# A change to a kernel

A Trainium2 kernel in Tile for eight cores. Each change is traced through the code before it is run; then its result is given, and at the end why.

## The inputs

From the reference program:

~~~python
D_MODEL = 1024
BATCH = 1
SEQ = 256
DEPTH = 2
N_HEADS = 8
HEAD_DIM = 64
V_HEAD_DIM = 2 * HEAD_DIM
ATTN_QK_W = N_HEADS * 2 * HEAD_DIM
ATTN_V_W = N_HEADS * V_HEAD_DIM
Q_BLOCK = 128
CONV_W = 1024
CONV_K = 3
NUM_BUCKETS = 32
MAX_DISTANCE = 128
FF_DENSE = 2816
N_EXPERTS = 8
TOP_K = 2
FF_EXPERT = 3584
RMS_EPS = 1e-6
IN_W = 2 * ATTN_QK_W + ATTN_V_W + 3 * CONV_W + 2 * D_MODEL
N_DENSE_LAYERS = (DEPTH + 1) // 2
N_MOE_LAYERS = DEPTH // 2
kernel_name = "hybrid_diffattn_shortconv_moe_trunk"
_drawn_inputs = setup_float32
def setup_float32(seed: int = 0) -> dict:
    key = jax.random.key(0)
    ks = jax.random.split(key, 17)
    f32 = jnp.float32
    nrm = lambda k, shape, s: (jax.random.normal(k, shape, f32) * s)
    x = jax.random.normal(ks[0], (BATCH, SEQ, D_MODEL), f32)
    rel_bias = nrm(ks[1], (NUM_BUCKETS, N_HEADS), 0.5)
    mix_norm_g = 1.0 + nrm(ks[2], (DEPTH, D_MODEL), 0.02)
    w_in = nrm(ks[3], (DEPTH, D_MODEL, IN_W), D_MODEL ** -0.5)
    lam_qk = nrm(ks[4], (DEPTH, 4, HEAD_DIM), 0.1)
    subln_g = 1.0 + nrm(ks[5], (DEPTH, V_HEAD_DIM), 0.02)
    conv_w = nrm(ks[6], (DEPTH, CONV_K, CONV_W), CONV_K ** -0.5)
    w_o_attn = nrm(ks[7], (DEPTH, ATTN_V_W, D_MODEL), ATTN_V_W ** -0.5)
    w_o_conv = nrm(ks[8], (DEPTH, CONV_W, D_MODEL), CONV_W ** -0.5)
    w_o = nrm(ks[9], (DEPTH, D_MODEL, D_MODEL), D_MODEL ** -0.5)
    ffn_norm_g = 1.0 + nrm(ks[10], (DEPTH, D_MODEL), 0.02)
    dense_w_gate_up = nrm(ks[11], (N_DENSE_LAYERS, D_MODEL, 2 * FF_DENSE), D_MODEL ** -0.5)
    dense_w_down = nrm(ks[12], (N_DENSE_LAYERS, FF_DENSE, D_MODEL), FF_DENSE ** -0.5)
    router_w = nrm(ks[13], (N_MOE_LAYERS, D_MODEL, N_EXPERTS), D_MODEL ** -0.5)
    expert_w_gate_up = nrm(ks[14], (N_MOE_LAYERS, N_EXPERTS, D_MODEL, 2 * FF_EXPERT), D_MODEL ** -0.5)
    expert_w_down = nrm(ks[15], (N_MOE_LAYERS, N_EXPERTS, FF_EXPERT, D_MODEL), FF_EXPERT ** -0.5)
    final_norm_g = 1.0 + nrm(ks[16], (D_MODEL,), 0.02)
    return {"x": x, "rel_bias": rel_bias, "mix_norm_g": mix_norm_g, "w_in": w_in,
            "lam_qk": lam_qk, "subln_g": subln_g, "conv_w": conv_w,
            "w_o_attn": w_o_attn, "w_o_conv": w_o_conv, "w_o": w_o,
            "ffn_norm_g": ffn_norm_g, "dense_w_gate_up": dense_w_gate_up,
            "dense_w_down": dense_w_down, "router_w": router_w,
            "expert_w_gate_up": expert_w_gate_up, "expert_w_down": expert_w_down,
            "final_norm_g": final_norm_g}
def setup_float32(seed=0):
    import zlib
    import numpy as np
    out = dict(_drawn_inputs(seed))
    spreads = {}
    factors = {}
    for name, (base, spread) in spreads.items():
        noise = np.random.default_rng([zlib.crc32(name.encode()), seed]).standard_normal(out[name].shape)
        drawn = base * np.exp(spread * noise) if base else spread * noise
        out[name] = __import__('jax').numpy.asarray(drawn.astype(out[name].dtype))
    for name, factor in factors.items():
        out[name] = (out[name] * factor).astype(out[name].dtype)
    return out
def setup_inputs():
    return {k: jnp.asarray(v).astype(jnp.bfloat16) for k, v in setup_float32(0).items()}
~~~

## The kernel

This version passes the check below. Parts that the changes do not touch are left out, as marked.

~~~python
import math
import numpy as np
import ml_dtypes
import concourse.bass as bass
import concourse.tile as tile
from concourse import mybir
BF = mybir.dt.bfloat16
F32 = mybir.dt.float32
H = mybir.dt.float16
I32 = mybir.dt.int32
U32 = mybir.dt.uint32
ALU = mybir.AluOpType
ACT = mybir.ActivationFunctionType
AX = mybir.AxisListType
CORES = ("core_a", "core_b", "hbm")
GROUPS = [list(range(8))]
EPS = 1e-6
FFD = 352
NCH = 14
CAP = 96
OUTSTANDING = 3
NRING = 48
# ... lines 23 to 35 left out
def _bucket(d):
    me = 16
    if d < me:
        return d
    v = np.log(np.float32(d) / np.float32(me)) / np.float32(math.log(128 / me)) * np.float32(32 - me)
    return min(me + int(np.int32(v)), 31)
def _consts():
    oh = np.zeros((33, 384), np.float32)
    for j in range(384):
        d = 255 - j
        if d >= 0:
            oh[_bucket(d), j] = 8.0
        else:
            oh[32, j] = -1e30
    return oh.astype(ml_dtypes.bfloat16)
def kernel(tc, ins, outs):
    nc = tc.nc
    out = outs[0]
    V, S, P, T = nc.vector, nc.scalar, nc.gpsimd, nc.tensor
# ... lines 55 to 59 left out
    with es:
# ... lines 61 to 63 left out
        wk = es.enter_context(tc.sbuf_pool(name="wk", bufs=1))
        acc = es.enter_context(tc.psum_pool(name="acc", bufs=4))
        aux = es.enter_context(tc.psum_pool(name="aux", bufs=3))
        dum = es.enter_context(tc.psum_pool(name="dum", bufs=1))
        dp = es.enter_context(tc.tile_pool(name="dp", bufs=1, space=bass.MemoryType.DRAM))
        hist = []
        queue = []
        def sync_dep(a, b, why):
            tc.add_manual_dep(a.ins, b.ins.name, mybir.DependencyInfo(
                mybir.DependencyClass.Sync, mybir.DependencyReason.DATA), reason=why)
        def bulk(o, i, depth=None, gate=None):
            ins_ = nc.sync.dma_start(o, i)
            depth = depth or (5 if len(hist) < 18 else OUTSTANDING)
            if len(hist) >= depth:
                sync_dep(ins_, hist[-depth], "bounded load queue")
            if gate is not None:
                sync_dep(ins_, gate, "loads after the exchange")
            hist.append(ins_)
            return ins_
        def pull(n, gate=None, depth=3):
            for _ in range(min(n, len(queue))):
                queue.pop(0)(depth, gate)
                gate = None
                if n > 4:
                    depth = 5
        def pk(ap):
            return ap.rearrange("(p k) c -> p k c", k=8)
        def rsq(o, i, scale):
            S.activation(o, i, ACT.Ln, scale=scale, bias=epst[:i.shape[0]])
            S.activation(o, o, ACT.Exp, scale=-0.5)
        def wtile():
            return ring.tile([128, 1024], BF, name="wt", tag="wt")
        def pin():
            last = {}
            for i in list(nc.cur_bb.bb.instructions):
                if getattr(i, 'engine', None) not in (mybir.EngineType.PE, mybir.EngineType.DVE, mybir.EngineType.Activation, mybir.EngineType.SP):
                    continue
                p = last.get(i.engine)
                if p is not None:
                    tc.add_manual_dep(i, p.name, mybir.DependencyInfo(
                        mybir.DependencyClass.NoSync, mybir.DependencyReason.DATA), reason="program order")
                last[i.engine] = i
        wsrc = cp.tile([128, 512], H, name="wsrc")
        V.memset(wsrc[:], 0.5)
        epst = cp.tile([128, 1], F32, name="epst")
        V.memset(epst[:], EPS)
        wps = dum.tile([128, 512], F32, name="wps")
        def warm(n):
            for _ in range(n):
                T.matmul(wps[:], lhsT=wsrc[:, 0:128], rhs=wsrc[:], start=True, stop=True)
        warm(4)
        xt = cp.tile([128, 2, 1024], BF, name="xt")
        xsrc = ins["x"][0].rearrange("(h p) d -> p h d", p=128)
        gsm = cp.tile([128, 4, 8], BF, name="gsm")
        cst = cp.tile([128, 384], H, name="cst")
        pid_v = V.partition_id()
        iof = cp.tile([128, 137], F32, name="iof")
        identf = cp.tile([128, 128], F32, name="identf")
# ... lines 122 to 126 left out
        identb = cp.tile([128, 128], BF, name="identb")
        nc.sync.dma_start(identb[:], idb[:, :])
        nc.sync.dma_start(gsm[:, 0, :], ins["mix_norm_g"][0].rearrange("(p k) -> p k", k=8))
        ident, ones, utri = cst[:, 0:128], cst[:, 128:256], cst[:, 256:384]
        S.preload_act_table_set("natural_log_exp_and_others")
        rb = cp.tile([33, 1], BF, name="rb")
        V.memset(rb[:], 1.0)
        S.dma_start(rb[0:32, :], ins["rel_bias"][:, :])
        oh = cp.tile([33, 384], BF, name="oh")
        S.dma_start(oh[:], ohd[:, :])
        onesf = cp.tile([128, 128], F32, name="onesf")
        V.memset(onesf[:], 1.0)
        lqb = cp.tile([1, 2, 4, 64], BF, name="lqb")
        sm8 = cp.tile([8, 128], BF, name="sm8")
        w_in = {}
        def load_win(l):
            src = pk(ins["w_in"][l])
            for k in range(8):
                def one(depth=None, gate=None, k=k):
                    t = wtile()
                    bulk(t[:], src[:, k, :], depth, gate)
                    w_in[l, k] = t
# ... lines 149 to 159 left out
                else:
                    queue.append(one)
        wo = {}
        def load_wo(l):
            for nm in ("w_o_conv", "w_o_attn", "w_o"):
                def one(depth=None, gate=None, nm=nm):
                    t = wtile()
                    t3 = t[:].rearrange("p (k c) -> p k c", k=8)
                    bulk(t3, pk(ins[nm][l]), depth, gate)
                    wo[nm, l] = t3
                queue.append(one)
        load_win(0)
        pid_sp = nc.sync.partition_id()
        gsrc = pk(ins["dense_w_gate_up"][0]).rearrange("p k (t c) -> p k t c", t=2)
        wgu = []
        for k in range(8):
            t = wtile()
            t3 = t[:, 0:2 * FFD].rearrange("p (t c) -> p t c", t=2)
            bulk(t3, gsrc[:, k, :, bass.ds(pid_sp * FFD, FFD)])
            wgu.append(t3)
        xr = cp.tile([128, 2, 128], BF, name="xr")
        load_wo(0)
        wdn = []
        dsrc = ins["dense_w_down"][0]
        for j in range(3):
            def one(depth=None, gate=None, j=j, n=min(128, FFD - 128 * j)):
                t = wtile()
                bulk(t[:n, :], dsrc[128 * j:128 * j + n, :], depth, gate)
                wdn.append(t)
            queue.append(one)
        gfr = cp.tile([1, 128], BF, name="gfr")
        nc.sync.dma_start(gfr[:], ins["final_norm_g"][:].unsqueeze(0))
        wrt = cp.tile([128, 8, 8], BF, name="wrt")
# ... lines 193 to 198 left out
        def load_gu(lst, off, c, hf, depth=None, gate=None):
            t = wtile()
            t3 = t[:].rearrange("p (k c) -> p k c", k=4)
            bulk(t3, egu[:, 4 * hf:4 * hf + 4, off + 256 * c:off + 256 * c + 256], depth, gate)
            lst[c][hf] = t3
        def load_dn(lst, c, hf, depth=None, gate=None):
            t = wtile()
            bulk(t[:], edn[c][:, hf, :], depth, gate)
            lst[c][hf] = t
        def queue_gu(c, wg, wu):
            for hf in range(2):
                for lst, off in ((wg, 0), (wu, 3584)):
                    queue.append(lambda depth=None, gate=None, a=(lst, off, c, hf): load_gu(*a, depth, gate))
        def queue_dn(c, wd):
            for hf in range(2):
                queue.append(lambda depth=None, gate=None, a=(wd, c, hf): load_dn(*a, depth, gate))
        for c in range(NCH + 2):
            if c < NCH:
# ... lines 217 to 220 left out
        rbb = cp.tile([33, 128], BF, name="rbb")
        bps = aux.tile([128, 512], F32, name="bps", tag="aux")
        brow = cp.tile([128, 384], BF, name="brow")
        bdr = dp.tile([128, 384], BF, name="bdr")
        bias = cp.tile([128, 256], BF, name="bias")
        skew = bdr[:, :].flatten()[127:127 + 128 * 383].rearrange("(p c) -> p c", c=383)[:, 0:256]
        g32 = cp.tile([128, 4, 8], F32, name="g32")
        V.tensor_copy(g32[:, 0, :], gsm[:, 0, :])
        xT, xss = [], []
        def x_in(h):
            ps = aux.tile([128, 8, 128], BF, name="xtp", tag="aux")
# ... lines 232 to 234 left out
            t = wk.tile([128, 8, 128], H, name=f"xa{h}", tag=f"xa{h}")
            V.tensor_tensor(t[:, 0:4, :], ps[:, 0:4, :],
                            g32[:, 0, 0:4].unsqueeze(2).to_broadcast([128, 4, 128]), ALU.mult)
            xT.append(t)
            ss = wk.tile([128, 1], F32, name=f"xss{h}")
            jk = wk.tile([128, 1024], H, name="xsq", tag="sq0")
            S.activation(jk[:], xt[:, h, :], ACT.Square, accum_out=ss[:])
            xss.append(ss)
            for k in range(4, 8):
                S.activation(t[:, k, :], ps[:, k, :], ACT.Copy, scale=g32[:, 0, k:k + 1])
# ... lines 245 to 247 left out
        def rb_(name, shape):
            return cp.tile(shape, H, name=name)
# ... lines 250 to 252 left out
        mr = [rb_(f"mr{h}", [128, 8, 128]) for h in range(2)]
        pr = [rb_(f"pr{h}", [128, 8, 128]) for h in range(2)]
        fr = [cp.tile([128, 8, 66], F32, name=f"fr{h}") for h in range(2)]
        tinyr = cp.tile([128, 8, 1], F32, name="tinyr")
        x1r = [[rb_(f"x1r{i}{h}", [128, 8, 128]) for h in range(2)] for i in range(2)]
        yr = x1r[1][0]
        shared = [t[:] for t in (*zr, *cr, *ar, *mr, *pr, *fr, tinyr, *x1r[0], *x1r[1])]
        NSEM = 30
        cc = es.enter_context(tc.collective(replica_groups=GROUPS, shared_outs=shared, sems=NSEM))
        semi = [0]
        def xchg(dst, src, pat, a2a=False, **kw):
            s = cc.sems[semi[0]]
            semi[0] += 1
            if a2a:
                inc = cc.remote_dma_broadcast_einops(dst, src, remote_sem=s, rearrange=pat, **kw)
            else:
                inc = cc.remote_dma_broadcast_einops(dst, src, remote_sem=s, repeat=pat, **kw)
            cc.wait_inc(s, inc, acquire=[dst])
        A2A = "R p S f -> S p R f"
        REMAP = "R (a b) f -> S (R a) b f"
        def sig(o, e):
            S.activation(e, e, ACT.Ln, bias=1.0)
            S.activation(o, e, ACT.Exp, scale=-1.0)
        def sq_of(xa, h):
            sq = wk.tile([128, 8, 128], H, name="sq", tag=f"sq{h}")
            V.tensor_tensor(sq[:], xa[:], xa[:], ALU.mult)
            V.tensor_tensor(sq[:, 0:4, :], sq[:, 0:4, :], sq[:, 4:8, :], ALU.add)
            return sq
        def rs_of(sq, h):
            ps = aux.tile([128, 128], F32, name="ssp", tag="aux")
            for k in range(4):
                T.matmul(ps[:], lhsT=ones, rhs=sq[:, k, :], start=(k == 0), stop=(k == 3))
            r = wk.tile([128, 128], F32, name="rs", tag=f"rs{h}")
            rsq(r[:], ps[:], 1.0 / 1024)
            return r
        qz = []
        for h in range(2):
            t = cp.tile([128, 2, 128], H, name=f"qz{h}")
            P.memset(t[:], 0.0)
            qz.append(t)
        def z_mm(pss, l, xa, h, k, m, first):
            T.matmul(pss[m // 4][:, m % 4, :], lhsT=w_in[l, k][:, m * 128:(m + 1) * 128], rhs=xa[h][:, k, :],
                     start=first, stop=(k == 7), skip_group_check=True)
        def z_out(pss, r, h, n=0):
            zs = wk.tile([128, 8, 128], H, name=f"zs{h}", tag=f"zs{h}")
            for i in range(2):
                g = V.tensor_tensor(zs[:, 4 * i:4 * i + 4, :], pss[i][:], r[:].unsqueeze(1).to_broadcast([128, 4, 128]), ALU.mult)
            xchg(zr[h][:], zs[:], A2A, a2a=True)
            pull(n, g)
        st = {}
        def conv(l, h, E):
            conv_a(l, h, E)
            conv_b(l, h, E)
        def conv_a(l, h, E):
            z = zr[h]
            u = wk.tile([128, 130], F32, name=f"u{h}", tag=f"u{h}")
            if h == 0:
                E.memset(u[:, 0:2], 0.0)
            else:
                E.tensor_copy(u[:, 0:2], st["u0"][:, 128:130])
            E.tensor_tensor(u[:, 2:130], z[:, 3, :], z[:, 5, :], ALU.mult)
            st[f"u{h}"] = u
            y = wk.tile([128, 128], F32, name=f"cy{h}", tag=f"cy{h}")
            st["cy", h] = y
            E.tensor_scalar(y[:], u[:, 2:130], smf[:, 3 * l + 2:3 * l + 3], None, ALU.mult)
        def conv_b(l, h, E):
            z, u, y = zr[h], st[f"u{h}"], st["cy", h]
            for t in (1, 0):
                wt = smf[:, 3 * l + t:3 * l + t + 1]
                if E is V:
                    V.scalar_tensor_tensor(y[:], u[:, t:t + 128], wt, y[:], ALU.mult, ALU.add)
                else:
                    y1 = wk.tile([128, 128], F32, name=f"cz{h}", tag=f"cz{h}{t}")
                    E.tensor_scalar(y1[:], u[:, t:t + 128], wt, None, ALU.mult)
                    E.tensor_tensor(y[:], y[:], y1[:], ALU.add)
            cs = wk.tile([128, 128], H, name=f"cs{h}", tag=f"cs{h}")
            g = E.tensor_tensor(cs[:], y[:], z[:, 4, :], ALU.mult)
            xchg(cr[h][:], cs[:], REMAP, sizes={"b": 8})
            pull(((0, 2), (0, 0))[l][h], g)
        def gates(h):
            g = wk.tile([128, 2, 128], F32, name=f"tg{h}", tag=f"tg{h}")
            S.activation(g[:], zr[h][:, 6:8, :], ACT.Exp, scale=-1.0)
            sig(g[:], g[:])
            st[f"tg{h}"] = g
        def vt(h):
            ps = aux.tile([128, 128], H, name="vps", tag="aux")
            T.transpose(ps[:], zr[h][:, 2, :], ident)
            v = wk.tile([128, 128], H, name=f"v{h}", tag=f"v{h}")
            S.activation(v[:], ps[:], ACT.Copy)
            st[f"v{h}"] = v
        def at1q(l, h):
            for m in range(2):
                V.tensor_copy(qz[h][64 * m:64 * m + 64, m, :], zr[h][64 * m:64 * m + 64, 0, :])
        def at1(l, h):
            nk = 128 * (h + 1)
            sp = acc.tile([128, 2, 256], F32, name="sp", tag="acc")
            for m in range(2):
                T.matmul(sp[:, m, :nk], lhsT=ident, rhs=bias[:, 256 - nk:256], start=(m == 0), stop=False, skip_group_check=True)
            for m in range(2):
                for kb in range(h + 1):
                    T.matmul(sp[:, m, kb * 128:(kb + 1) * 128], lhsT=qz[h][:, m, :],
                             rhs=zr[kb][:, 1, :], start=False, stop=True, skip_group_check=True)
            st["sp", h] = sp
        def at1n(h):
            nk = 128 * (h + 1)
            sp = st["sp", h]
            nmx = wk.tile([128, 2], F32, name="nmx", tag=f"nmx{h}")
            V.tensor_reduce(nmx[:], sp[:, :, :nk], AX.X, ALU.max)
            V.tensor_scalar(nmx[:], nmx[:], -0.125, None, ALU.mult)
            st["nmx", h] = nmx
        def at2(l, h):
            nk = 128 * (h + 1)
            sp, nmx = st["sp", h], st["nmx", h]
            pe = wk.tile([128, 2, 256], F32, name="pe", tag=f"pe{h}")
            sm = wk.tile([128, 2], F32, name="sm", tag=f"sm{h}")
            for m in (1, 0):
                S.activation(pe[:, m, :nk], sp[:, m, :nk], ACT.Exp, bias=nmx[:, m:m + 1], scale=0.125, accum_out=sm[:, m:m + 1])
            st["pe", h], st["sm", h] = pe, sm
        def at3w(l, h):
            nk = 128 * (h + 1)
            pe, sm = st["pe", h], st["sm", h]
            rc = wk.tile([128, 2], F32, name="rc", tag=f"rc{h}")
            V.reciprocal(rc[:, 1:2], sm[:, 1:2])
            V.scalar_tensor_tensor(rc[:, 0:1], rc[:, 1:2], nlam[:, l:l + 1], sm[:, 0:1], ALU.mult, ALU.mult)
            w = wk.tile([128, 256], H, name="wd", tag=f"wd{h}")
            V.scalar_tensor_tensor(w[:, :nk], pe[:, 1, :nk], rc[:, 0:1], pe[:, 0, :nk], ALU.mult, ALU.add)
            e0 = wk.tile([128, 1], F32, name="e0", tag=f"e0{h}")
            V.scalar_tensor_tensor(e0[:], sm[:, 0:1], 128 * EPS, sm[:, 0:1], ALU.mult, ALU.mult)
            st["w", h], st["e0", h] = w, e0
        def at3(l, h, nw=0):
            w = st["w", h]
            dg = wk.tile([128, 128], H, name="dg", tag=f"dg{h}")
            V.tensor_scalar(dg[:], ident, st["e0", h][:], None, ALU.mult)
            st["dg", h] = dg
            wtp = aux.tile([128, 2, 128], H, name="wtp", tag="aux")
            for kb in range(h + 1):
                T.transpose(wtp[:, kb, :], w[:, kb * 128:(kb + 1) * 128], ident)
            warm(nw)
            wT = wk.tile([128, 2, 128], H, name="wT", tag=f"wT{h}")
            V.tensor_copy(wT[:, :h + 1, :], wtp[:, :h + 1, :])
            op = acc.tile([128, 2, 128], F32, name="op", tag="acc")
            for kb in range(h + 1):
                T.matmul(op[:, 0, :], lhsT=st[f"v{kb}"][:], rhs=wT[:, kb, :], start=(kb == 0), stop=(kb == h))
            osq = wk.tile([128, 128], H, name="osq", tag=f"osq{h}")
            S.activation(osq[:], op[:, 0, :], ACT.Square)
            st["op", h], st["dg", h], st["osq", h] = op, dg, osq
        def oss(h, nw=0):
            ps = aux.tile([128, 128], F32, name="oss", tag="aux")
            T.matmul(ps[:], lhsT=ones, rhs=st["dg", h][:], start=True, stop=False)
            warm(nw)
            T.matmul(ps[:], lhsT=ones, rhs=st["osq", h][:], start=False, stop=True)
            orr = wk.tile([128, 128], F32, name="orr", tag=f"orr{h}")
            S.activation(orr[:], ps[:], ACT.Ln, scale=1.0 / 128)
            S.activation(orr[:], orr[:], ACT.Exp, scale=-0.5)
            st["orr", h] = orr
        def at4(l, h):
            op, orr = st["op", h], st["orr", h]
            a = wk.tile([128, 128], H, name=f"a{h}", tag=f"a{h}")
            g = V.scalar_tensor_tensor(a[:], op[:, 0, :], smf[:, 6 + l:7 + l], orr[:], ALU.mult, ALU.mult)
            xchg(ar[h][:], a[:], REMAP, sizes={"b": 8})
            pull(((0, 0), (3, 0))[l][h], g)
        def oconv_mm(l, h):
            cps = aux.tile([128, 128], F32, name="cps", tag="aux")
            for k in range(8):
                T.matmul(cps[:], lhsT=wo["w_o_conv", l][:, k, :], rhs=cr[h][:, k, :], start=(k == 0), stop=(k == 7))
            st["cps", h] = cps
        def oconv_v(h):
            mc = wk.tile([128, 128], F32, name=f"mc{h}", tag=f"mc{h}")
            V.tensor_tensor(mc[:], st["cps", h][:], st[f"tg{h}"][:, 1, :], ALU.mult)
            st["mc", h] = mc
        def oattn(l, h):
            aps = aux.tile([128, 128], F32, name="aps", tag="aux")
            for k in range(8):
                T.matmul(aps[:], lhsT=wo["w_o_attn", l][:, k, :], rhs=ar[h][:, k, :], start=(k == 0), stop=(k == 7))
            st["aps", h] = aps
        def oattn_v(l, h):
            aps = st["aps", h]
            ma = wk.tile([128, 128], F32, name=f"ma{h}", tag=f"ma{h}")
            g = V.tensor_tensor(ma[:], aps[:], st[f"tg{h}"][:, 0, :], ALU.mult)
            mb = wk.tile([128, 128], H, name=f"mb{h}", tag=f"mb{h}")
            g2 = V.tensor_tensor(mb[:], ma[:], st["mc", h][:], ALU.add)
            xchg(mr[h][:], mb[:], REMAP, sizes={"b": 8})
            pull(((1, 1), (1, 0))[l][h], g2 if h else g)
        def add_res(ps, h, dst, nm, n):
            xb = wk.tile([128, 128], H, name=f"xb{h}", tag=f"xb{h}")
            g = V.tensor_tensor(xb[:], ps[:], xres[h][:], ALU.add)
            xchg(dst[h][:], xb[:], REMAP, sizes={"b": 8})
            pull(n, g)
            def later():
                xn = cp.tile([128, 128], F32, name=f"{nm}{h}")
                V.tensor_tensor(xn[:], ps[:], xres[h][:], ALU.add)
                xres[h] = xn
            if h == 0:
# ... lines 446 to 448 left out
        def oproj(l, h, dst):
            ops = aux.tile([128, 128], F32, name="ops", tag="aux")
            for k in range(8):
                T.matmul(ops[:], lhsT=wo["w_o", l][:, k, :], rhs=mr[h][:, k, :], start=(k == 0), stop=(k == 7))
            add_res(ops, h, dst, f"xn{l}", (l, (13, 999)[l])[h])
# ... lines 454 to 534 left out
        def ffn_up(xa, h, sq):
            gps = []
            for j in range(3):
                n = min(128, FFD - 128 * j)
                gp = acc.tile([128, 2, 256], F32, name="gp", tag="acc")
                gps.append(gp)
                for t in range(2):
                    for k in range(8):
                        T.matmul(gp[:n, t, :128], lhsT=wgu[k][:, t, 128 * j:128 * j + n], rhs=xa[h][:, k, :],
                                 start=(k == 0), stop=(k == 7), skip_group_check=True)
                if j == 0:
                    r = rs_of(sq, h) if sq is not None else None
            return gps, r
        ths, t1s = {}, {}
        def ffn_act(gps, r, h, js):
            for j in js:
                n = min(128, FFD - 128 * j)
                gs = wk.tile([128, 2, 128], F32, name="gs", tag=("pe0", "pe1", "gs2")[j])
                V.tensor_tensor(gs[:n], gps[j][:n, :, :128], r[:n].unsqueeze(1).to_broadcast([n, 2, 128]), ALU.mult)
                th = wk.tile([128, 128], F32, name="th", tag=f"th{j}")
                S.activation(th[:n], gs[:n, 0, :], ACT.Exp, scale=-1.0)
                sig(th[:n], th[:n])
                t1 = wk.tile([128, 128], F32, name="t1", tag=f"t1{j}")
                V.tensor_tensor(t1[:n], gs[:n, 0, :], gs[:n, 1, :], ALU.mult)
                ths[h, j], t1s[h, j] = th, t1
        def ffn_hid(h):
            hid = wk.tile([128, 3, 128], H, name=f"hid{h}", tag=f"hid{h}")
            for j in range(3):
                n = min(128, FFD - 128 * j)
                V.tensor_tensor(hid[:n, j, :], t1s[h, j][:n], ths[h, j][:n], ALU.mult)
            return hid
        def ffn_down(hid, h):
            pb = wk.tile([128, 8, 128], H, name=f"pb{h}", tag=f"zs{h}")
            dps = [acc.tile([128, 4, 128], F32, name="dps", tag="acc") for _ in range(2)]
            for j in range(3):
                n = min(128, FFD - 128 * j)
                for m in range(8):
                    T.matmul(dps[m // 4][:, m % 4, :], lhsT=wdn[j][:n, m * 128:m * 128 + 128], rhs=hid[:n, j, :],
                             start=(j == 0 and m % 4 == 0), stop=(j == 2), skip_group_check=True)
            return pb, dps
        def ffn_out(pb, dps, h):
            V.tensor_copy(pb[:, 0:4, :], dps[0][:])
            g = S.activation(pb[:, 4:8, :], dps[1][:], ACT.Copy)
            xchg(pr[h][:], pb[:], A2A, a2a=True)
            pull((1, 1)[h], g)
        def ffn_sum(h, dst):
            sps = aux.tile([128, 128], F32, name="sps", tag="aux")
            for k in range(8):
                T.matmul(sps[:], lhsT=ident, rhs=pr[h][:, k, :], start=(k == 0), stop=(k == 7))
            add_res(sps, h, dst, "xf", (1, 7)[h])
        def fold_gu(ks):
            for k in ks:
                f = wgu[k].bitcast(H)
                V.tensor_scalar(f, wgu[k], g32[:, 2, k:k + 1], None, ALU.mult)
                wgu[k] = f
        def fold_in(ks):
            for k in ks:
                f = w_in[1, k][:].bitcast(H)
                if k < 4:
                    S.activation(f, w_in[1, k][:], ACT.Copy, scale=g32[:, 1, k:k + 1])
                else:
                    V.tensor_scalar(f, w_in[1, k][:], g32[:, 1, k:k + 1], None, ALU.mult)
                w_in[1, k] = f
        zp = [[acc.tile([128, 4, 128], F32, name=f"zp{i}", tag="acc") for i in range(2)] for _ in range(2)]
# ... lines 599 to 601 left out
        def rs_v():
            for h in range(2):
                d = wk.tile([128, 128], F32, name="dgx", tag=f"dgx{h}")
                V.tensor_scalar(d[:], ident, xss[h][:], None, ALU.mult)
                dgx.append(d)
        def rs_in():
            for h in range(2):
                ps = aux.tile([128, 128], F32, name="ssp", tag="aux")
                T.matmul(ps[:], lhsT=onesf[:], rhs=dgx[h][:], start=True, stop=True)
                r = wk.tile([128, 128], F32, name="rs", tag=f"rs{h}")
                rsq(r[:], ps[:], 1.0 / 1024)
                r0.append(r)
        smf = cp.tile([128, 8], F32, name="smf")
        lpr = cp.tile([1, 2, 2, 64], F32, name="lpr")
        lsm = cp.tile([1, 4], F32, name="lsm")
        lex = cp.tile([1, 4], F32, name="lex")
        lam1 = cp.tile([1, 2], F32, name="lam1")
        onef = cp.tile([1, 128], F32, name="onef")
        nlam = cp.tile([128, 2], F32, name="nlam")
        V.memset(onef[:], 1.0)
        def taps():
            ps = aux.tile([128, 8], BF, name="smp", tag="aux")
            T.transpose(ps[:], sm8[:], identb[:8, :8])
            V.tensor_copy(smf[:], ps[:])
            for l in range(2):
                V.tensor_scalar(smf[:, 6 + l:7 + l], smf[:, 6 + l:7 + l], 1.0 - lam_init[l], None, ALU.mult)
        def lam_v():
            for l in range(2):
                for c in range(2):
                    V.tensor_tensor(lpr[:, l, c, :], lqb[:, l, 2 * c, :], lqb[:, l, 2 * c + 1, :], ALU.mult)
            V.tensor_reduce(lsm[:], lpr[:].rearrange("p a b c -> p (a b) c"), AX.X, ALU.add)
            S.activation(lex[:], lsm[:], ACT.Exp)
            for l in range(2):
                V.tensor_tensor(lam1[:, l:l + 1], lex[:, 2 * l + 1:2 * l + 2], lex[:, 2 * l:2 * l + 1], ALU.subtract)
                V.tensor_scalar(lam1[:, l:l + 1], lam1[:, l:l + 1], -lam_init[l], None, ALU.add)
        def lam_bc():
            lps = aux.tile([128, 512], F32, name="lps", tag="aux")
            T.matmul(lps[:, 0:2], lhsT=onef[:], rhs=lam1[:], start=True, stop=True)
            V.tensor_copy(nlam[:], lps[:, 0:2])
        def bias_row():
            T.matmul(bps[:, :384], lhsT=rbb[:], rhs=oh[:], start=True, stop=True)
            V.tensor_copy(brow[:], bps[:, :384])
            P.dma_start(bdr[:, :], brow[:])
            P.dma_start(bias[:], skew)
        def res_in():
            for h in range(2):
                V.tensor_copy(xr[:, h, :], xt[:, h, bass.ds(pid_v * 128, 128)])
        def res_t():
            for h in range(2):
                ps = aux.tile([128, 128], BF, name="xrp", tag="aux")
                T.transpose(ps[:], xr[:, h, :], identb)
                t = cp.tile([128, 128], F32, name=f"xres{h}")
                V.tensor_copy(t[:], ps[:])
                xres.append(t)
        V.tensor_copy(rbb[:], rb[:].to_broadcast([33, 128]))
        for k, zh in ((0, 0), (1, 0), (0, 1), (2, 0), (1, 1), (3, 0), (2, 1), (4, 0),
# ... lines 658 to 660 left out
            if (k, zh) == (0, 0):
                x_in(1)
                bias_row()
                V.tensor_copy(ident, identb[:])
                V.tensor_scalar(utri, iota1, pidx, None, ALU.is_gt)
                V.tensor_copy(identf[:], identb[:])
                res_in()
                rs_v()
# ... lines 669 to 683 left out
        def fill0(i):
            if i == 0:
                fold_gu(range(4))
            if i == 1:
                fold_in(range(4))
            if i == 2:
                fold_gu(range(4, 6))
            if i == 3:
                fold_gu(range(6, 8))
# ... lines 693 to 714 left out
        def z1():
            sq = sq_of(x1r[1][0], 0)
            st["later"]()
            for h in range(2):
                pss = [acc.tile([128, 4, 128], F32, name=f"zp{i}", tag="acc") for i in range(2)]
                zs = wk.tile([128, 8, 128], H, name=f"zs{h}", tag=f"zs{h}")
# ... lines 721 to 742 left out
        gfr32 = wk.tile([1, 128], F32, name="gfr32")
        V.tensor_copy(gfr32[:], gfr[:])
        wrf = cp.tile([128, 8, 8], F32, name="wrf")
        wr2 = cp.tile([128, 8, 16], BF, name="wr2")
        def wr_prep(i):
            if i == 1:
                V.tensor_tensor(wrf[:], wrt[:], g32[:, 3, :].unsqueeze(2).to_broadcast([128, 8, 8]), ALU.mult)
                V.tensor_copy(wr2[:, :, 0:8], wrf[:])
                V.tensor_tensor(wr2[:, :, 8:16], wrf[:], wr2[:, :, 0:8], ALU.subtract)
# ... lines 752 to 756 left out
        gps = [acc.tile([128, 4, 128], F32, name="gps", tag="acc") for _ in range(2)]
        he = cp.tile([128, 8, CAP], H, name="he")
        pps, pes = [], []
        def route_a(h):
            lg = aux.tile([128, 8], F32, name="lg", tag="aux")
# ... lines 762 to 764 left out
            sq = wk.tile([128, 8, 128], H, name="tsq", tag=f"sq{h}")
            if h == 0:
                S.activation(sq[:, 0:4, :], xa[h][:, 0:4, :], ACT.Square)
                V.tensor_tensor(sq[:, 4:8, :], xa[h][:, 4:8, :], xa[h][:, 4:8, :], ALU.mult)
            else:
                V.tensor_tensor(sq[:], xa[h][:], xa[h][:], ALU.mult)
            mx = wk.tile([128, 8], F32, name="mx", tag=f"mx{h}")
            V.max(mx[:], lg[:])
            sl = cp.tile([128, 8], H, name=f"sel{h}")
            V.tensor_scalar(sl[:], lg[:], mx[:, 1:2], None, ALU.is_ge)
            sel.append(sl)
            lgl = wk.tile([128, 8], F32, name="lgl", tag=f"lo{h}")
            V.tensor_copy(lgl[:], lg[:])
            lgs.append(lgl)
            mxs.append(mx)
            ht = cp.tile([128, 8, 128], H, name=f"ht{h}")
            htok.append(ht)
            def norm():
                tss = aux.tile([128, 1], F32, name="tss", tag="aux")
                for k in range(8):
                    T.matmul(tss[:], lhsT=sq[:, k, :], rhs=ones[:, 0:1], start=(k == 0), stop=(k == 7))
                rt = wk.tile([128, 1], F32, name="rt", tag=f"rt{h}")
                rsq(rt[:], tss[:], 1.0 / 1024)
                rts.append(rt)
            if h == 1:
                norm()
            tp = [p_.tile([128, 4, 128], H, name="tp", tag=t_) for p_, t_ in ((acc, "acc"), (aux, "aux"))]
            for k in range(8):
                T.transpose(tp[k // 4][:, k % 4, :], xa[h][:, k, :], ident)
            S.activation(ht[:, 0:4, :], tp[0][:], ACT.Copy)
            if h == 0:
                V.tensor_copy(ht[:, 4:8, :], tp[1][:])
            pp = aux.tile([128, 8], F32, name="pp", tag="aux")
            if h == 1:
                T.matmul(pp[:], lhsT=ones, rhs=sel[0][:], start=True, stop=False)
            T.matmul(pp[:], lhsT=utri, rhs=sl[:], start=(h == 0), stop=True)
            pps.append(pp)
            if h == 0:
                norm()
            tps.append(tp)
        def route_b(h):
            pp = pps[h]
            p1 = cp.tile([128, 8], F32, name=f"pos{h}")
            V.scalar_tensor_tensor(p1[:], pp[:], 1.0, sel[h][:], ALU.add, ALU.mult)
            pos1.append(p1)
            pe_ = wk.tile([128, 1], F32, name="pe_", tag=f"pe_{h}")
            V.tensor_copy(pe_[:], p1[:, bass.ds(pid_v, 1)])
            pes.append(pe_)
        def route_c(h):
            d = cp.tile([128, CAP], H, name=f"D{h}")
            V.tensor_scalar(d[:], iota1[:, :CAP], pes[h][:], rts[h][:], ALU.is_equal, ALU.mult)
            D.append(d)
        route_a(0)
        route_b(0)
        warm(1)
        route_a(1)
        warm(1)
        route_c(0)
        route_b(1)
        route_c(1)
        V.tensor_copy(htok[1][:, 4:8, :], tps[1][1][:])
        for h in range(2):
            if h == 1:
                warm(1)
            for i in range(2):
                for k in range(4):
                    T.matmul(gps[i][:, k, :CAP], lhsT=htok[h][:, 4 * i + k, :], rhs=D[h][:], start=(h == 0 and k == 0), stop=(h == 1),
                             skip_group_check=True)
        for i in range(2):
            if i == 0:
                for k in (0, 2):
                    V.tensor_tensor(he[:, k:k + 2, :], gps[0][:, k:k + 2, :CAP], g32[:, 3, k:k + 2].unsqueeze(2).to_broadcast([128, 2, CAP]), ALU.mult)
            else:
                for k in range(2):
                    S.activation(he[:, 4 + k, :], gps[1][:, k, :CAP], ACT.Copy, scale=g32[:, 3, 4 + k:5 + k])
                V.tensor_tensor(he[:, 6:8, :], gps[1][:, 2:4, :CAP], g32[:, 3, 6:8].unsqueeze(2).to_broadcast([128, 2, CAP]), ALU.mult)
        ST = cp.tile([128, 2, 8, 128], H, name="ST")
        xtk = []
        def gates2(h):
            mx, rt = mxs[h], rts[h]
            mi = wk.tile([128, 8], U32, name="mi", tag=f"mi{h}")
            V.max_index(mi[:], mx[:], lgs[h][:])
            ix = wk.tile([128, 2], F32, name="ix", tag=f"ix{h}")
            V.tensor_copy(ix[:], mi[:, 0:2])
            s2 = wk.tile([128, 8], F32, name="s2", tag=f"s2{h}")
            V.tensor_scalar(s2[:], iota8, ix[:, 1:2], None, ALU.is_equal)
            df = wk.tile([128, 1], F32, name="df", tag="df")
            V.tensor_tensor(df[:], mx[:, 0:1], mx[:, 1:2], ALU.subtract)
            V.tensor_tensor(df[:], df[:], rt[:], ALU.mult)
            th = wk.tile([128, 1], F32, name="gth", tag="gth")
            S.activation(th[:], df[:], ACT.Exp, scale=-1.0)
            gg = wk.tile([128, 2], F32, name="gg", tag="gg")
            V.tensor_scalar(gg[:, 0:1], th[:], 1.0, None, ALU.add)
            V.reciprocal(gg[:, 0:1], gg[:, 0:1])
            V.tensor_tensor(gg[:, 1:2], th[:], gg[:, 0:1], ALU.mult)
            c = cp.tile([128, 8], F32, name=f"cw{h}")
            V.tensor_scalar(c[:], s2[:], gg[:, 1:2], None, ALU.mult)
            c1 = wk.tile([128, 8], F32, name="c1", tag="c1")
            V.tensor_scalar(c1[:], iota8, ix[:, 0:1], gg[:, 0:1], ALU.is_equal, ALU.mult)
            V.tensor_tensor(c[:], c[:], c1[:], ALU.add)
            cw.append(c)
        sds = []
        def st_v(h, e0):
            for e in range(4):
                d = wk.tile([128, CAP], H, name="sd", tag="sd", bufs=8)
                V.tensor_scalar(d[:], iota1[:, :CAP], pos1[h][:, e0 + e:e0 + e + 1], cw[h][:, e0 + e:e0 + e + 1], ALU.is_equal, ALU.mult)
                sds.append(d)
        def st_t(h, e0):
            tp = aux.tile([128, 4, 128], H, name="stp", tag="aux")
            for e in range(4):
                T.transpose(tp[:CAP, e, :], sds.pop(0)[:], ident)
            S.activation(ST[:CAP, h, e0:e0 + 4, :], tp[:CAP], ACT.Copy)
        def xtok(h):
            ps = aux.tile([128, 128], F32, name="xkp", tag="aux")
            T.transpose(ps[:], xres[h][:], identf)
            t = cp.tile([128, 128], F32, name=f"xtk{h}")
            V.tensor_copy(t[:], ps[:])
            xtk.append(t)
        fs = [cp.tile([128, 66], F32, name=f"fs{h}") for h in range(2)]
        ow = []
        flag = cp.tile([1, 1], I32, name="flag")
        def count():
            ps = aux.tile([128, 8], F32, name="cnt", tag="aux")
            for h in range(2):
                T.matmul(ps[:], lhsT=ones, rhs=sel[h][:], start=(h == 0), stop=(h == 1))
            mxc = wk.tile([128, 1], F32, name="mxc", tag="mxc")
            V.tensor_reduce(mxc[:], ps[:], AX.X, ALU.max)
            V.tensor_scalar(flag[:], mxc[0:1, :], float(CAP), None, ALU.is_gt)
        gfb = cp.tile([128, 128], F32, name="gfb")
        def fill(c):
            if c == 9:
                ps = aux.tile([128, 128], F32, name="gfp", tag="aux")
                T.matmul(ps[:], lhsT=onef[:], rhs=gfr32[:], start=True, stop=True)
                V.tensor_copy(gfb[:], ps[:])
            if c == 1:
                count()
            if c in (2, 3):
                gates2(c - 2)
            elif 4 <= c <= 9:
                if c > 5:
                    st_t((c - 6) // 2, 4 * ((c - 6) % 2))
                if c < 8:
                    st_v((c - 4) // 2, 4 * ((c - 4) % 2))
            elif c == 10:
                xtok(0)
                xtok(1)
            elif c == 11:
                for h in range(2):
                    V.memset(fs[h][:, 65:66], 0.0)
                    w_ = cp.tile([128, 2], F32, name=f"ow{h}")
                    V.tensor_copy(w_[:, 0:1], pos1[h][:, bass.ds(pid_v, 1)])
                    V.tensor_copy(w_[:, 1:2], cw[h][:, bass.ds(pid_v, 1)])
                    V.tensor_scalar(w_[:, 0:1], w_[:, 0:1], float(CAP), w_[:, 1:2], ALU.is_gt, ALU.mult)
                    ow.append(w_)
        hids = {}
        CT = NCH - 2
        yt, yps = [], []
        def down_t(c):
            for jj in range(2):
                for m in range(8):
                    T.matmul(yt[m // 4][:, m % 4, :CAP], lhsT=wd[c][jj][:, 128 * m:128 * m + 128], rhs=hids[c][:, jj, :],
                             start=(c == 0 and jj == 0 and m % 4 == 0), stop=(c == CT - 1 and jj == 1), skip_group_check=True)
        for c in range(NCH):
            gp = acc.tile([128, 2, 2, 128], F32, name="gp", tag="acc")
            for t, w in ((0, wg), (1, wu)):
                for jj in range(2):
                    for k in range(8):
                        T.matmul(gp[:, t, jj, :CAP], lhsT=w[c][k // 4][:, k % 4, jj * 128:jj * 128 + 128], rhs=he[:, k, :],
                                 start=(k == 0), stop=(k == 7), skip_group_check=True)
            if c == NCH - 1:
                down_t(c - 2)
                ytb = wk.tile([128, 8, CAP], H, name="ytb", tag="zs1")
                V.tensor_copy(ytb[:, 0:4, :], yt[0][:, :, :CAP])
            th = wk.tile([128, 2, CAP], F32, name="eth", tag=f"pe{c % 2}")
            S.activation(th[:], gp[:, 0, :, :CAP], ACT.Exp, scale=-1.0)
            sig(th[:], th[:])
            t1 = wk.tile([128, 2, CAP], F32, name="et1", tag=f"sq{c % 2}")
            V.tensor_tensor(t1[:], th[:], gp[:, 0, :, :CAP], ALU.mult)
            hd = wk.tile([128, 2, CAP], H, name="hd", tag="hd", bufs=4)
            V.tensor_tensor(hd[:], t1[:], gp[:, 1, :, :CAP], ALU.mult)
            hids[c] = hd
            if c == 1:
                yt.extend(acc.tile([128, 4, 128], F32, name=f"yt{i}", tag="acc") for i in range(2))
            if 2 <= c < NCH - 1:
                down_t(c - 2)
            fill(c)
        yps.extend(aux.tile([128, 512], F32, name=f"yp{i}", tag="aux") for i in range(2))
        S.activation(ytb[:, 4:8, :], yt[1][:, :, :CAP], ACT.Copy)
        def down1(c, jj):
            for i in range(2):
                T.matmul(yps[i][:CAP], lhsT=hids[c][:, jj, :], rhs=wd[c][jj][:, 512 * i:512 * i + 512],
                         start=(c == CT and jj == 0), stop=(c == NCH - 1 and jj == 1), skip_group_check=True)
        down1(CT, 0)
        for m in range(8):
            T.matmul(yps[m // 4][:CAP, 128 * (m % 4):128 * (m % 4) + 128], lhsT=ytb[:, m, :], rhs=ident,
                     start=False, stop=False, skip_group_check=True)
        down1(CT, 1)
        down1(CT + 1, 0)
        down1(CT + 1, 1)
        ys = wk.tile([128, 8, 128], H, name="ys", tag="zs0")
        V.tensor_copy(ys[:CAP, 0:4, :], yps[0][:CAP].rearrange("p (a b) -> p a b", a=4))
        S.activation(ys[:CAP, 4:8, :], yps[1][:CAP].rearrange("p (a b) -> p a b", a=4), ACT.Copy)
        xchg(yr[:CAP], ys[:CAP], A2A, a2a=True)
        fps = [aux.tile([128, 512], F32, name="fps", tag="aux")[:, 0:128], wps[:, 0:128]]
        T.matmul(fps[0], lhsT=identf[:], rhs=xtk[0][:], start=True, stop=False, skip_group_check=True)
        warm(8)
        T.matmul(fps[1], lhsT=identf[:], rhs=xtk[1][:], start=True, stop=False, skip_group_check=True)
        for h in range(2):
            for e in range(8):
                T.matmul(fps[h], lhsT=ST[:CAP, h, e, :], rhs=yr[:CAP, e, :], start=False, stop=(e == 7), skip_group_check=True)
        pin()
        del hist[:]
        over = nc.values_load(flag[0:1, 0:1], min_val=0, max_val=1)
        with tc.If(over > 0):
            hx = wk.tile([128, 8, 256], H, name="hxa", tag="hxa")
            for h in range(2):
                r = rs_of(sq_of(xa[h], h), h)
                t = wk.tile([128, 8, 128], H, name="hx", tag=f"xa{h}")
                V.tensor_tensor(t[:], xa[h][:], r[:].unsqueeze(1).to_broadcast([128, 8, 128]), ALU.mult)
                V.tensor_tensor(hx[:, :, 128 * h:128 * h + 128], t[:], g32[:, 3, :].unsqueeze(2).to_broadcast([128, 8, 128]), ALU.mult)
            yo = [[acc.tile([128, 512], F32, name="yo", tag="acc") for _ in range(2)] for _ in range(2)]
            for c in range(NCH):
                ow_ = [[[None] * 2 for _ in range(NCH)] for _ in range(3)]
                queue_gu(c, *ow_[:2])
                queue_dn(c, ow_[2])
                pull(6)
                g_, u_, d_ = (o[c] for o in ow_)
                for jj in range(2):
                    gp = aux.tile([128, 2, 256], F32, name="go", tag="aux")
                    for t, w in ((0, g_), (1, u_)):
                        for k in range(8):
                            T.matmul(gp[:, t, :], lhsT=w[k // 4][:, k % 4, jj * 128:jj * 128 + 128],
                                     rhs=hx[:, k, :], start=(k == 0), stop=(k == 7), skip_group_check=True)
                    th = wk.tile([128, 256], F32, name="oth", tag="pe0")
                    S.activation(th[:], gp[:, 0, :], ACT.Exp, scale=-1.0)
                    sig(th[:], th[:])
                    V.tensor_tensor(th[:], th[:], gp[:, 0, :], ALU.mult)
                    hd = wk.tile([128, 2, 128], H, name="ohd", tag="hd", bufs=4)
                    V.tensor_tensor(hd[:].rearrange("p a b -> p (a b)"), th[:], gp[:, 1, :], ALU.mult)
                    for h in range(2):
                        for i in range(2):
                            T.matmul(yo[h][i][:], lhsT=hd[:, h, :], rhs=d_[jj][:, 512 * i:512 * i + 512],
                                     start=(c == 0 and jj == 0), stop=(c == NCH - 1 and jj == 1))
            for h in range(2):
                yw = wk.tile([128, 8, 128], H, name="yw", tag=f"sq{h}")
                for i in range(2):
                    V.tensor_scalar(yw[:, 4 * i:4 * i + 4, :], yo[h][i][:].rearrange("p (a b) -> p a b", a=4),
                                    ow[h][:, 0:1], None, ALU.mult)
                xchg(pr[h][:], yw[:], A2A, a2a=True)
            for h in range(2):
                for k in range(8):
                    T.matmul(fps[h], lhsT=ident, rhs=pr[h][:, k, :], start=False, stop=(k == 7), skip_group_check=True)
        tiny = cp.tile([128, 1], F32, name="tiny")
        V.memset(tiny[:], 0.0)
        xchg(tinyr[:], tiny[:], "R p f -> S p R f")
        for h in range(2):
            ps = fps[h]
            V.tensor_tensor(fs[h][:, 0:64].bitcast(H), ps, gfb[:], ALU.mult)
            junk = wk.tile([128, 128], H, name="junk", tag="junk")
            S.activation(junk[:], ps, ACT.Square, accum_out=fs[h][:, 64:65])
            xchg(fr[h][:], fs[h][:], "R p f -> S p R f")
        odst = out[0].rearrange("(h p) (r f) -> h p r f", p=128, f=128)
        rrs = []
        for h in range(2):
            ss = wk.tile([128, 1], F32, name="fss", tag=f"fss{h}")
            V.tensor_reduce(ss[:], fr[h][:, :, 64], AX.X, ALU.add)
            rr = wk.tile([128, 1], F32, name="frr", tag=f"frr{h}")
            rsq(rr[:], ss[:], 1.0 / 1024)
            rrs.append(rr)
        for h in range(2):
            ob = wk.tile([128, 8, 128], BF, name="ob", tag=f"zs{h}")
            for i in range(2):
                V.tensor_scalar(ob[:, 4 * i:4 * i + 4, :], fr[h][:, 4 * i:4 * i + 4, 0:64].bitcast(H), rrs[h][:], None, ALU.mult)
                if h == 1:
                    (nc.sync, S)[i].dma_start(odst[h][:, 4 * i:4 * i + 4, :], ob[:, 4 * i:4 * i + 4, :])
            if h == 0:
                nc.sync.dma_start(odst[h], ob[:])
        pin()
~~~

## The check

Each version is built for the chip and then run in the instruction-level simulator with its race detector on. The run must end, and the outputs must be finite and agree with the reference within bounds. A version can fail by a data race, a semaphore race, a deadlock, NaN or inf, wrong values, a read of memory that it has not written, or a refusal by the build. The simulator fills memory that was never written with NaN and refuses most reads of bytes that still belong to an earlier tile. Tile gives a tile its slot at its first write; tiles of one tag take their slots in the order in which the code first writes them, while other ready work may be reordered; a deadlock over slots is found when the kernel is built.

## Change 1, to the kernel above

~~~diff
--- before.py
+++ after.py
@@ -965,13 +965,18 @@
         V.tensor_copy(ys[:CAP, 0:4, :], yps[0][:CAP].rearrange("p (a b) -> p a b", a=4))
         S.activation(ys[:CAP, 4:8, :], yps[1][:CAP].rearrange("p (a b) -> p a b", a=4), ACT.Copy)
         xchg(yr[:CAP], ys[:CAP], A2A, a2a=True)
-        fps = [aux.tile([128, 512], F32, name="fps", tag="aux")[:, 0:128], wps[:, 0:128]]
-        T.matmul(fps[0], lhsT=identf[:], rhs=xtk[0][:], start=True, stop=False, skip_group_check=True)
         warm(8)
-        T.matmul(fps[1], lhsT=identf[:], rhs=xtk[1][:], start=True, stop=False, skip_group_check=True)
+        fps = [wps[:, 0:128], wps[:, 128:256]]
+        for h in range(2):
+            T.matmul(fps[h], lhsT=identf[:], rhs=xtk[h][:], start=(h == 0), stop=False, skip_group_check=True)
         for h in range(2):
             for e in range(8):
                 T.matmul(fps[h], lhsT=ST[:CAP, h, e, :], rhs=yr[:CAP, e, :], start=False, stop=(e == 7), skip_group_check=True)
+        extra = []
+        for h in range(2):
+            t = wk.tile([128, 128], F32, name=f"extra{h}", tag=f"t1{h}")
+            V.memset(t[:], 0.0)
+            extra.append(t)
         pin()
         del hist[:]
         over = nc.values_load(flag[0:1, 0:1], min_val=0, max_val=1)
@@ -1012,16 +1017,19 @@
                                     ow[h][:, 0:1], None, ALU.mult)
                 xchg(pr[h][:], yw[:], A2A, a2a=True)
             for h in range(2):
+                ps = aux.tile([128, 128], F32, name="ops2", tag="aux")
                 for k in range(8):
-                    T.matmul(fps[h], lhsT=ident, rhs=pr[h][:, k, :], start=False, stop=(k == 7), skip_group_check=True)
+                    T.matmul(ps[:], lhsT=ident, rhs=pr[h][:, k, :], start=(k == 0), stop=(k == 7))
+                V.tensor_copy(extra[h][:], ps[:])
         tiny = cp.tile([128, 1], F32, name="tiny")
         V.memset(tiny[:], 0.0)
         xchg(tinyr[:], tiny[:], "R p f -> S p R f")
         for h in range(2):
-            ps = fps[h]
-            V.tensor_tensor(fs[h][:, 0:64].bitcast(H), ps, gfb[:], ALU.mult)
+            tot = wk.tile([128, 128], F32, name="tot", tag=f"th{h}")
+            V.tensor_tensor(tot[:], fps[h], extra[h][:], ALU.add)
+            V.tensor_tensor(fs[h][:, 0:64].bitcast(H), tot[:], gfb[:], ALU.mult)
             junk = wk.tile([128, 128], H, name="junk", tag="junk")
-            S.activation(junk[:], ps, ACT.Square, accum_out=fs[h][:, 64:65])
+            S.activation(junk[:], tot[:], ACT.Square, accum_out=fs[h][:, 64:65])
             xchg(fr[h][:], fs[h][:], "R p f -> S p R f")
         odst = out[0].rearrange("(h p) (r f) -> h p r f", p=128, f=128)
         rrs = []
~~~

### Trace

1. The diff, hunk by hunk.
 - Hunk 1a: the `aux` tile `fps` goes. `fps = [wps[:, 0:128], wps[:, 128:256]]` puts both halves in the one bank of `dum`. `warm(8)` now precedes both opening matmuls, and `start=True` stays only for h = 0.
 - Hunk 1b: new `extra{h}`, [128,128] F32, in `wk` under tags `t10` and `t11`, zeroed on DVE before `pin()`.
 - Hunk 2a: inside the `If`, the sums over `pr[h]` go to a new `aux` tile `ops2`, then by DVE into `extra[h]`.
 - Hunk 2b: after the `If`, `tot` ([128,128] F32, tags `th0`, `th1`) takes `fps[h]` plus `extra[h]`. The product with `gfb` and the Square read `tot`.
 - No exchange or explicit semaphore changes.

2. Bits of the shared bank. The last of `warm(8)` writes `wps[:]`, 512 columns over 128 partitions, with `start=True`, so all 512 columns end with their bits set and hold warm data.
 - h = 0: `start=(h == 0)` is true. `lhsT=identf[:]` is 128 columns wide, so all four quadrants are in the region. The Trainium skill's PSUM page says such a matmul clears the bits over the whole 2 KiB bank for the quadrants written, not the data. Columns 0..127 are overwritten and their bits set; 128..511 are left clear.
 - h = 1: `start=False` onto columns 128..255, whose bits are clear. Overwrite, bits set. The warm values there are not added.
 - e loop, h = 0: e = 0, 3, 7 all have `start=False` on columns 0..127 with bits set: add. h = 1 the same on 128..255.
 The K of the e matmuls is 96 (`ST[:CAP, h, e, :]`) but their M is 128, so the output covers the same partitions as the opening matmul. No second `start=True` reaches this bank afterwards, so neither half loses its sum.

3. Could a `warm` land between those matmuls, or h = 1 run before h = 0? All write one tile, `wps`, on PE. `warm(8)` overlaps both slices, so tracking by access keeps it first. The h = 0 and h = 1 opening matmuls touch disjoint columns, and a swap would be fatal: h = 1 would add onto warm data. `pin()` runs after them in the same block and chains every PE instruction to its predecessor with `p = last.get(i.engine)`. The skill's TensorE page has matmuls start and complete in program order. Closed by `pin()`. No `warm` call stands after `warm(8)` in the printed remainder.

4. Multi-pass F32. `identf` and `xtk` are F32. If the machine splits such a matmul into passes, the first pass at h = 1 overwrites on clear bits and later passes add on set ones; correct as well. Operand shapes are [128,128] by [128,128], with output `[128,128]` F32 inside one bank.

5. Does the bank collide? Readers of `wps` are now the two `V.tensor_tensor(tot[:], fps[h], extra[h][:], ALU.add)`. For h = 0, PE work on `fps[1]` could still be in flight in the same bank, where formerly it had another one. Is there an order? Both halves are slices of one tile, and Tile's bank tracker serialises two engines on one bank within a tensor, so the DVE read waits for the last PE write, the h = 1, e = 7 matmul. ACT no longer reads PSUM here: `S.activation(junk[:], tot[:], ...)` is SBUF. DVE against DVE is a single engine. No pair of engines is left free on this bank.

6. `extra` under `t10`, `t11`. The earlier owners are `t1` in `ffn_act`, `tag=f"t1{j}"`, j = 0..2, F32 [128,128]: the same 512 bytes per partition. Their last reader is `ffn_hid`, whose result feeds `ffn_down`, before the routing. The MoE loop's `t1` uses `sq{c % 2}`, not these tags. So the slots are releasable before the memset, and that release does not need the memset. In the DVE chain the memsets stand after the `ys` copy and depend on nothing later. No cycle.

7. Who writes `extra` before its read? The memset covers all 128 by 128 elements ahead of the branch. Not taken: zero is read. Taken: `V.tensor_copy(extra[h][:], ps[:])` replaces all of it. The read after the `If` is on DVE and follows either writer by Tile's tracking of the tile. Could the memset sink below the branch and erase the copy? It is traced before the `If`, which Tile schedules as a unit, and the copy is a write after a write on the same tile. Closed.

8. `ops2` in `aux`, 3 slots. Formerly `fps[0]` held one through the `If`; now none is held, since `yps` (2 slots) ends with the `ys` copies. Inside: `ssp` twice, then `go` 14 × 2 = 28 times, each freed by its DVE reads; then `ops2` twice, each freed by its copy. `start=(k == 0)` resets its own bank; k = 1..7 add. `yo` holds the four `acc` slots as before and is not needed by `ops2` beyond the `yw` exchange. No slot wait can close on itself.

9. `tot` under `th0`, `th1`. Earlier owner: `th` in `ffn_act`, `tag=f"th{j}"`, F32 [128,128], same size, last read in `ffn_hid`. The other sigmoid tiles use `pe0`, `pe1`, or `gth`. Both tiles are distinct across h, so h = 1 does not overwrite `tot` while ACT squares h = 0.

10. Operands and values. The `tot` add has one PSUM input and one SBUF input, as the skill's one-PSUM-tensor limit for VectorE requires, and all three start at partition 0. The product with `gfb` is SBUF only, into `fs[h][:, 0:64].bitcast(H)`, 128 halves, filled exactly. `accum_out` still goes to column 64. Arithmetic: residual plus experts in `fps[h]`, plus overflow in `extra[h]`, is the same sum as before, in F32. Nothing is rounded to H before the product.

11. Removed waits. The matmuls in the `If` no longer write `fps`, so DVE's tail read no longer waits on them for `fps`; it waits instead through `extra`, whose copy reads `ops2`. The wait for `pr[h]` stays with `xchg` and the `ops2` matmuls.

12. Left-out lines (parts of `add_res`, `at3`, `route_a`, the mixers) lie before the tail and cannot alter the traced order of `wps` there.

13. Forecast. The riskiest new access is the h = 1 opening matmul with `start=False` onto a bank full of warm data; it is closed by `start=(h == 0)`, which clears the whole bank, and by `pin()`, which holds h = 0 first. The shared-bank read at the tail is closed by the single `wps` tile. No fault was found; a pass is expected.

Verdict before the run: it passes the check (chance of passing: 90 in 100).

### Result

The version passed the check.

## Why change 1 passed

A near version deadlocked:

~~~text
concourse.bass_interp.DeadlockException: Deadlock detected!
Tile ssp_2722 (needed by I-2717, BassTileConditionalBlock from kernel.py::983) is waiting for a slot of tag 'aux' of pool 'aux' (bufs=3); only 1 of that tag's slots is held (by fps_2672), but this control-flow block can't start until as many are free as its body uses.
If the tiles on a line above must be live at the same time, raise bufs= for their tag or give some of them another tag.
Core 0, ins I-3735, InstRemoteDMABroadcastHostgenTriggerAnt from kernel.py::269 deadlocked waiting for instruction I-3712, InstRemoteWaitInc from kernel.py::270 to start in instruction I-3735
[cut]
~~~

From that version to this one:

~~~diff
--- before.py
+++ after.py
@@ -966,8 +966,8 @@
         S.activation(ys[:CAP, 4:8, :], yps[1][:CAP].rearrange("p (a b) -> p a b", a=4), ACT.Copy)
         xchg(yr[:CAP], ys[:CAP], A2A, a2a=True)
-        fps = [aux.tile([128, 512], F32, name="fps", tag="aux")[:, 0:128], wps[:, 0:128]]
-        T.matmul(fps[0], lhsT=identf[:], rhs=xtk[0][:], start=True, stop=False, skip_group_check=True)
         warm(8)
-        T.matmul(fps[1], lhsT=identf[:], rhs=xtk[1][:], start=True, stop=False, skip_group_check=True)
+        fps = [wps[:, 0:128], wps[:, 128:256]]
+        for h in range(2):
+            T.matmul(fps[h], lhsT=identf[:], rhs=xtk[h][:], start=(h == 0), stop=False, skip_group_check=True)
         for h in range(2):
             for e in range(8):
~~~

The place where this change could most easily have broken is the slots of `aux` (bufs=3) at the `If`. The body allocates `ssp`, `go` and the new `ops2` there, all under tag `aux`. The line that keeps it right is `fps = [wps[:, 0:128], wps[:, 128:256]]`: the final sums sit in the `dum` bank, and the `yps` tiles end with the `ys` copies, so no `aux` tile has to live across the block.

The near version kept `aux.tile([128, 512], F32, name="fps", tag="aux")[:, 0:128]`, read after the `If`. Its message states the rule: the block "can't start until as many are free as its body uses", with one slot held by `fps_2672` and `ssp_2722` waiting. The message also lists an exchange's send that waits for an `InstRemoteWaitInc` to start. The kernel before the change also held `fps` there, but its body wrote `fps` itself and had no `ops2`; which of these let it build is not shown.

Sharing one bank brings a second risk, which `start=(h == 0)` closes. By the Trainium skill's PSUM page the h = 0 matmul clears the written bits of the whole bank, after `warm(8)` had set them, so h = 1 overwrites columns 128 to 255 and later matmuls add. `pin()` keeps that order.

On a chip. No chip run of this version is shown, and a pass in the simulator leaves that open.

The trace in hindsight. The forecast was right. Step 8 decided the slots ("now none is held") and steps 2 and 3 the shared bank. Step 8 did not know the rule that the block needs its body's `aux` slots free before it starts; the message supplies it. False words: step 8, "each freed by its DVE reads": `ssp` is read only by ACT, in `rsq`, and `go` is also read by ACT in `S.activation(th[:], gp[:, 0, :], ACT.Exp, scale=-1.0)`. Step 9, "The other sigmoid tiles use `pe0`, `pe1`, or `gth`": `gates` calls `sig` on tag `tg{h}`. Step 12 counts `at3` among the functions with left-out parts, but `at3` is printed whole. None of these affects the outcome. Step 6 places the FFN before the routing, and step 9 calls its `th` the earlier owner, though the FFN's calls are left out. The pass settles that the tags of `extra` and `tot` build without a slot cycle; whether the check's run took the overflow branch is not shown.

To carry over. When a change adds tiles inside a conditional block, count the slots of each tag that tiles living across the block and not used in its body still hold, since, as the message shows for `aux`, the block can't start until as many are free as its body uses. When such a sum moves into a PSUM bank that it shares, on the same quadrants, with another sum still open, check that only the first matmul of the two sums has `start=True`.
